# A change to a kernel

A Trainium2 kernel in Tile. Each change is traced through the code before it is run; then its result is given, and at the end why.

## The inputs

From the reference program:

~~~python
D_MODEL = 1024
BATCH = 1
SEQ = 512
DEPTH = 1
HEAD_DIM = 64
N_ATT_HEADS = 12
ATT_WIDTH = N_ATT_HEADS * HEAD_DIM
DILATED_PATTERNS = ((128, 1), (512, 4), (2048, 16))
ATT_BLOCK = 128
SSM_EXPAND = 2
SSM_INNER = SSM_EXPAND * D_MODEL
SSM_HEAD_DIM = 64
SSM_HEADS = SSM_INNER // SSM_HEAD_DIM
SSM_GROUPS = 8
SSM_STATE = 128
SSM_CONV = 4
SSM_CHUNK = 128
CONV_DIM = SSM_INNER + 2 * SSM_GROUPS * SSM_STATE
FFN_HIDDEN = 4 * D_MODEL
N_BRANCHES = 2
IN_SPLITS = (ATT_WIDTH, ATT_WIDTH, ATT_WIDTH, SSM_INNER, CONV_DIM, SSM_HEADS, N_BRANCHES * D_MODEL)
IN_PROJ_WIDTH = sum(IN_SPLITS)
RMS_EPS = 1e-6
D_MIX = D_MODEL
D_CONV = D_MIX // 2
D_RET = D_MIX - D_CONV
N_RET_HEADS = 4
RET_HEAD_DIM = D_RET // N_RET_HEADS
CONV_WIDTH = 31
CHUNK = 128
D_FF = ((8 * D_MODEL // 3 + 255) // 256) * 256
D_PLE = 256
ROPE_BASE = 10000.0
EPS = 1e-6
D_IN = 2 * D_CONV + 4 * D_RET
_drawn_inputs = setup_inputs
def setup_inputs(seed=0):
    out = dict(first_inputs(seed))
    for name, value in second_inputs(seed + 1).items():
        if name != "x":
            out[name + "_2"] = value
    return out
def setup_inputs(seed=0):
    import zlib
    import numpy as np
    out = dict(_drawn_inputs(seed))
    spreads = {}
    factors = {'b_gate': 8.0,
     'mix_pre_norm_2': 6.559,
     'conv_dw_b_2': 22.25,
     'conv_ln_w_2': 46.185,
     'conv_ln_b_2': 46.036,
     'mix_post_norm_2': 33.197,
     'ffn_pre_norm_2': 41.984,
     'ffn_post_norm_2': 174.815,
     'ple_post_norm_2': 200.0}
    for name, (base, spread) in spreads.items():
        noise = np.random.default_rng([zlib.crc32(name.encode()), seed]).standard_normal(out[name].shape)
        drawn = base * np.exp(spread * noise) if base else spread * noise
        out[name] = __import__('jax').numpy.asarray(drawn.astype(out[name].dtype))
    for name, factor in factors.items():
        out[name] = (out[name] * factor).astype(out[name].dtype)
    return out
~~~

## The kernel

This version passes the check below. Parts that the changes do not touch are left out, as marked.

~~~python
from contextlib import ExitStack
from types import SimpleNamespace
import concourse.bass as bass
import concourse.tile as tile
from concourse import mybir
from concourse._compat import with_exitstack
F32 = mybir.dt.float32
F32R = mybir.dt.float32r
AF = mybir.ActivationFunctionType
ALU = mybir.AluOpType
PSUM = bass.MemoryType.PSUM
P = 128
S = 512
D = 1024
NT = S // P
# ... lines 16 to 29 left out
def constants():
# ... lines 31 to 43 left out
    mult = ((delta >= 0) & (delta <= 128)) * 1 + ((delta >= 0) & (delta <= 512) & (delta % 4 == 0)) * 1 \
# ... lines 45 to 50 left out
    cos, sin = np.cos(ang).T.astype(f), np.sin(ang).T.astype(f)
# ... lines 52 to 61 left out
def kernel_body(
    ctx: ExitStack, tc: tile.TileContext,
    x, norm_mix_pre_w, w_in, b_gate, conv_w, conv_b, dt_bias, a_log, d_skip, ssm_norm_w,
    w_att_proj, w_ssm_proj, w_out, norm_mix_post_w, norm_ffn_pre_w, w_up, w_down,
# ... lines 66 to 69 left out
):
    nc = tc.nc
    act, dve, pool, pe, dma = nc.scalar, nc.vector, nc.gpsimd, nc.tensor, nc.sync
    const = ctx.enter_context(tc.tile_pool(name="const", bufs=1))
    wp = ctx.enter_context(tc.tile_pool(name="wp", bufs=1))
    wrp = ctx.enter_context(tc.tile_pool(name="wrp", bufs=2))
    wsp = ctx.enter_context(tc.tile_pool(name="wsp", bufs=6))
    nbp = ctx.enter_context(tc.tile_pool(name="nbp", bufs=2))
    smp = ctx.enter_context(tc.tile_pool(name="smp", bufs=4))
    psp = ctx.enter_context(tc.tile_pool(name="psp", bufs=8, space=PSUM))
    def ps_tile(name):
        return psp.tile([P, 512], F32, tag="ps", name=name)
    N = SimpleNamespace(extra=None, slots=0, pools=0)
# ... lines 83 to 104 left out
    def side(gen, delay=0.0, after=None):
        t = SimpleNamespace(gen=gen, ready=state.clock + delay, done=False, after=after)
        tasks.append(t)
        return t
    def require(*ts):
        for t in ts:
            while not t.done:
                live = [q for q in tasks if q.after is None or q.after.done]
                nxt = min(live, key=lambda q: q.ready)
                state.clock = max(state.clock, nxt.ready)
                run_stage(nxt)
    def free_size(ap):
        n = 1
# ... lines 118 to 130 stand in the diff
    c0_sb = const.tile([P, 3 * P + 32 + P + 16], F32, name="c0_sb")
    ident = c0_sb[:, 0:P]
    triu = c0_sb[:, P:2 * P]
    ones = c0_sb[:, 2 * P:3 * P]
    sel = const.tile([P, 32], F32R, name="sel")
    ones_r = const.tile([P, P], F32R, name="ones_r")
# ... lines 137 to 145 left out
    def norm_vec(v, name):
        t = nbp.tile([P, D], F32, tag="nb", name=name)
        dma.dma_start(t, bcast_rows(v, D))
        return t
    def slot(name):
        N.slots += 1
        if N.extra is not None and N.slots % 8 >= 6:
            return N.extra.tile([P, 2, 1024], F32R, tag="wx", name=name)
        return wsp.tile([P, 2, 1024], F32R, tag="ws", name=name)
    lo_eng = {"e": dve}
# ... lines 156 to 161 stand in the diff
            r = load()
            lo_eng["e"] = dve
            return r
        return f
    def load_fm(pieces, nk, name):
        raw = wrp.tile([P, 2048], F32, tag="wr", name=f"{name}r")
        width = sum(n for _, n in pieces)
        rv = raw[:, :nk * width].rearrange("p (k c) -> p k c", k=nk)
        c = 0
        for src, n in pieces:
            dma.dma_start(rv[:, :, c:c + n], src.rearrange("(k p) c -> p k c", p=P))
            c += n
        slots = []
        for m in range(width // P):
            s = slot(f"{name}s{m}")
            v = s[:, :, :nk * P].rearrange("p h (k c) -> p h k c", k=nk)
            split_weights(v[:, 0], v[:, 1], rv[:, :, m * P:(m + 1) * P])
            slots.append(v)
        return slots
    def load_tm(pieces, nk, per, name):
        raw = wrp.tile([P, 2048], F32, tag="wr", name=f"{name}r")
        width = sum(n for _, n in pieces)
        rv = raw[:, :nk * width].rearrange("p (k c) -> p k c", k=nk)
        c = 0
        for src, n in pieces:
            dma.dma_start(rv[:, :, c:c + n], src.rearrange("(k p) c -> p k c", p=P))
            c += n
        res = []
        for k in range(0, nk, per):
            m = min(per, nk - k)
            s = slot(f"{name}s{k}")
            v = s[:, :, :m * width].rearrange("p h (k c) -> p h k c", k=m)
            split_weights(v[:, 0], v[:, 1], rv[:, k:k + m, :])
            for j in range(m):
                res.append((v[:, 0, j, :], v[:, 1, j, :]))
        return res
    def fm_mm(ps, w, xf, ks, first=True, last=True, n0=0, n1=S):
        n = len(ks)
        for i, (kw, kx) in enumerate(ks):
            hi, lo = xf(kx, 0)[:, n0:n1], xf(kx, 1)[:, n0:n1]
            mm(ps[:, n0:n1], lhsT=w[:, 0, kw, :], rhs=hi, start=first and i == 0, stop=False)
# ... lines 203 to 216 stand in the diff
        dve.tensor_sub(dst[:, 1], src, dst[:, 0])
    units = []
    def unit(load, compute):
        units.append((load, compute))
    def step(fn):
        units.append((None, lambda _: fn()))
    AHEAD = 2
    def run_units():
        pend = []
        nxt = far = 0
        for i in range(len(units)):
# ... lines 228 to 233 left out
            while nxt <= min(far, len(units) - 1):
                pend.append(units[nxt][0]() if units[nxt][0] else None)
# ... lines 236 to 239 left out
    def rstd_of(parts, name):
        v = smp.tile([P, 1], F32, tag="ms", name=f"{name}v")
        if len(parts) == 2:
            dve.tensor_scalar(v, parts[0], parts[1], EPS, op0=ALU.add, op1=ALU.add)
        else:
            dve.tensor_scalar(v, parts[0], 1.0, EPS, op0=ALU.mult, op1=ALU.add)
# ... lines 246 to 248 left out
    def square_sum(src, junk, name):
        ss = smp.tile([P, 1], F32, tag="ss", name=f"{name}ss", bufs=8)
        act.activation(junk, src, AF.Square, scale=1.0 / 32.0, accum_out=ss)
        return ss
    def to_fm(src, u, t, name):
        for hf in range(2):
            ps = ps_tile(f"{name}{hf}")
            pv = ps.rearrange("p (k c) -> p k c", k=4)
            for k in range(4):
                tr(pv[:, k, :], src[:, (hf * 4 + k) * P:(hf * 4 + k + 1) * P], ident)
            sl = slice(hf * 4, hf * 4 + 4)
            act.copy(u[:, 0, sl, t * P:(t + 1) * P], pv)
            dve.tensor_sub(u[:, 1, sl, t * P:(t + 1) * P], pv, u[:, 0, sl, t * P:(t + 1) * P])
    def u_acc(u):
        return lambda k, hl: u[:, hl, k, :]
    up = ctx.enter_context(tc.tile_pool(name="up", bufs=1))
    spill = ctx.enter_context(tc.tile_pool(name="spill", bufs=1, space=bass.MemoryType.DRAM))
# ... lines 266 to 268 left out
    def next_u(name):
        return up.tile([P, 2, KD, S], F32R, tag="U", name=name)
    def pools(stack, *specs):
        for name, bufs, *rest in specs:
            kw = {"side": rest[0]} if rest else {}
            N.pools += 1
            setattr(N, name, stack.enter_context(tc.tile_pool(name=f"{name}_{N.pools}", bufs=bufs, **kw)))
    def ld(w, c, n, r0=0, nk=8, name=""):
        return lambda: load_fm([(w[r0:r0 + nk * P, c:c + n], n)], nk, name)
# ... lines 278 to 280 left out
    U = next_u("U1")
    XU = u_acc(U)
    u_ready = {}
# ... lines 284 to 327 left out
    x0p = x0s.enter_context(tc.tile_pool(name="x0", bufs=4, side="right"))
# ... lines 329 to 335 left out
    def first_norm(t):
        xn = x0p.tile([P, D], F32, tag="xn", name=f"xn_{t}", bufs=2)
        junk = x0p.tile([P, D], F32, tag="xj", name=f"xj_{t}", bufs=1)
        def gen():
# ... lines 340 to 344 left out
            if t == 0:
# ... lines 346 to 348 left out
                for h in range(2):
# ... lines 350 to 353 left out
                    sl = slice(4 * h, 4 * h + 4)
# ... lines 355 to 391 left out
        act.activation(e, ax, AF.Exp, scale=-1.0)
        dve.tensor_scalar(u1, e, 1.0, None, op0=ALU.add)
        act.activation(lu, u1, AF.Ln)
        act.activation(rr, lu, AF.Exp, scale=-1.0)
# ... lines 396 to 405 left out
        ps = ps_tile("dtps")
# ... lines 407 to 422 left out
    def v_first():
        def raw(name, rows, cols):
            r = wrp.tile([P, 2048], F32, tag="wr", name=f"{name}r")
            rv = r.rearrange("p (k c) -> p k c", k=4)
# ... lines 427 to 443 left out
        for j, (k0, nk) in enumerate(((0, 3), (3, 3), (6, 2))):
            r = x0p.tile([P, 864], F32, tag="wr1", name=f"wv2{j}r", bufs=3)
            rv = r[:, :nk * 288].rearrange("p (k c) -> p k c", k=nk)
# ... lines 447 to 452 left out
        pss = [ps_tile(f"v0_{t}") for t in range(NT)]
# ... lines 454 to 461 left out
        for j, rv in enumerate(rv1):
            nk = rv.shape[1]
# ... lines 464 to 477 left out
    def v_compute1(ws):
        for t in range(NT):
            ps = ps_tile(f"v1_{t}")
            tm_mm(ps[:, 0:288], ws, XU, t)
            act.copy(vT[:, t, 512:768], ps[:, 0:256])
            dve.tensor_copy(dtraw[:, t, :], ps[:, 256:288])
        v_end()
        held["dt"] = side(dt_math())
    w_v1 = v_first()
    unit(lambda: w_v1, v_compute1)
    AO = []
    slopes = alibi()
    OFF = [0, 128, 384, 768]
    def attention(qs, kk, kl, pr):
        ps_of = {}
        scs = []
        for e in range(2):
            h = 2 * pr + e
            G = scp.tile([P, 896], F32, tag="G", name=f"G{h}", bufs=1)
            dve.scalar_tensor_tensor(G, c1_sb[:, 0:896], -slopes[h], c1_sb[:, 896:1792], op0=ALU.mult, op1=ALU.add)
            sc = scp.tile([P, 1280], F32, tag=f"sc{e}", name=f"sc{h}", bufs=1)
            scs.append(sc)
            mx = smp.tile([P, NT], F32, tag="mx", name=f"mx{h}")
            ls = smp.tile([P, NT], F32, tag="ls", name=f"ls{h}")
            b0, b1, b2_ = (ps_tile(f"S{h}_{i}") for i in range(3))
            views = [b1[:, 384:512], b0[:, 0:256], b1[:, 0:384], b2_]
            for i in (1, 2, 0, 3):
                w = (i + 1) * P
                mm(views[i], lhsT=qs[e][:, i * P:(i + 1) * P], rhs=kk[e][:, 0:w], start=True, stop=False)
                mm(views[i], lhsT=qs[e][:, i * P:(i + 1) * P], rhs=kl[e][:, 0:w], start=False, stop=True)
            for i in (1, 2, 0, 3):
                w = (i + 1) * P
                dve.tensor_tensor_reduce(
                    out=sc[:, OFF[i]:OFF[i] + w], in0=views[i], in1=G[:, 384 - i * P:512], scale=0.125,
                    scalar=-3e38, op0=ALU.add, op1=ALU.max, accum_out=mx[:, i:i + 1])
            dve.tensor_scalar(mx, mx, -1.0, None, op0=ALU.mult)
            for i in range(NT):
                w = (i + 1) * P
                sl = sc[:, OFF[i]:OFF[i] + w]
                act.activation(sl, sl, AF.Exp, bias=mx[:, i:i + 1], accum_out=ls[:, i:i + 1])
            dve.reciprocal(ls, ls)
            for i in range(NT):
                w = (i + 1) * P
                sl = sc[:, OFF[i]:OFF[i] + w]
                dve.tensor_scalar(sl, sl, ls[:, i:i + 1], None, op0=ALU.mult)
            yield L_ATT[e]
        PTs = []
        for e in range(2):
            h = 2 * pr + e
            sc = scs[e]
            banks = [ps_tile(f"pt{h}_{b}") for b in range(3)]
            where = {0: (banks[0], 0), 1: (banks[1], 0), 2: (banks[2], 0), 3: (banks[1], 384)}
# ... lines 530 to 535 left out
            act.copy(PT[:, 0:512], banks[0])
            dve.tensor_copy(PT[:, 512:1024], banks[1])
            act.copy(PT[:, 1024:1280], banks[2][:, 0:256])
            PTs.append({0: PT[:, 0:512], 1: PT[:, 512:896], 2: PT[:, 1024:1280], 3: PT[:, 896:1024]})
            yield L_ATT[2 + e]
        po = ps_tile(f"o{pr}")
        for j in range(NT):
            for e in range(2):
                h = 2 * pr + e
                mm(po[64 * e:64 * e + 64, j * P:S], lhsT=vT[:, j, h * 64:(h + 1) * 64], rhs=PTs[e][j],
                   start=(j == 0), stop=(j == NT - 1))
        ao = N.aop.tile([P, 2, S], F32R, tag="ao", name=f"ao{pr}")
        split_fm(ao, po)
# ... lines 549 to 554 stand in the diff
            own = [slice(0, 64), slice(64, 128)]
            ps = ps_tile(f"q{pr}")
            fm_mm(ps, ws[0], XU, KK8)
            for e in range(2):
                act.copy(qs[e][own[e]], ps[own[e]])
                dve.tensor_sub(qs[e][own[1 - e]], ps[own[e]], qs[e][own[e]])
            ps = ps_tile(f"k{pr}")
            fm_mm(ps, ws[1], XU, KK8)
            for e in range(2):
                act.copy(kk[e][own[e]], ps[own[e]])
                act.copy(kk[e][own[1 - e]], ps[own[e]])
                dve.tensor_sub(kl[e][own[e]], ps[own[e]], kk[e][own[e]])
            held["att", pr] = side(attention(qs, kk, kl, pr), 3.0, held.get(("att", pr - 1)))
        return f
    for pr in range(6):
        unit(ld2((wi[:, Q0 + pr * P:Q0 + (pr + 1) * P], P), (wi[:, K0 + pr * P:K0 + (pr + 1) * P], P), f"wqk{pr}"),
             qk_compute(pr))
# ... lines 572 to 577 stand in the diff
                blk = kind * 8 + 2 * i + m
                if kind == 0:
                    t = N.gap.tile([P, S], F32, name=f"gt{blk}")
                else:
                    t = N.gp.tile([P, S], F32, tag="cv", name=f"gt{blk}")
                act.activation(t, ps, AF.Sigmoid, bias=b_gateT[:, blk:blk + 1])
                if kind == 0:
                    gt[blk] = t
                else:
                    dma.dma_start(gs_dram[2 * i + m], t)
# ... lines 588 to 593 stand in the diff
                fm_mm(ps, ws[m], lambda k, hl: AO[k][:, hl, :], [(k, k) for k in range(6)])
                t = gt[2 * i + m]
                dve.tensor_mul(t, ps, t)
                dma.dma_start(att_dram[2 * i + m], t)
        return f
    for i in range(4):
# ... lines 600 to 605 stand in the diff
        require(held["dt"])
        att.close()
        pools(ssd, ("yp", 8), ("accp", 1))
        N.ssm_acc = N.accp.tile([P, KD, S], F32, name="ssm_acc")
        pools(grp, ("gp", 2), ("g1", 1))
    step(open_ssd)
    Y = {}
    def conv_block(ps, blk, dst, name):
        acc = N.gp.tile([P, S], F32, tag="cv", name=f"cv{name}")
        act.activation(acc, ps, AF.Identity, scale=convT[:, 96 + blk:97 + blk], bias=conv_bT[:, blk:blk + 1])
        for j in range(1, 4):
            dve.scalar_tensor_tensor(acc[:, j:], ps[:, :S - j], convT[:, (3 - j) * 32 + blk:(3 - j) * 32 + blk + 1],
                                     acc[:, j:], op0=ALU.mult, op1=ALU.add)
        act.activation(dst, acc, AF.Silu)
    def ssd_group(g, xF, Bf, Cf, zs):
        gp, g1 = N.gp, N.g1
        hs = slice(4 * g, 4 * g + 4)
        xd = g1.tile([P, NT, 256], F32, tag="xd", name=f"xd{g}")
        xdd = g1.tile([P, 3, 256], F32, tag="xdd", name=f"xdd{g}")
        for cc in range(2):
            ps = ps_tile(f"xT{g}_{cc}")
# ... lines 627 to 630 left out
            p4 = ps.rearrange("p (c h q) -> p c h q", c=2, h=4)
            n = [P, 2, 4, 64]
            dve.tensor_tensor(xd[:, 2 * cc:2 * cc + 2].rearrange("p c (h q) -> p c h q", h=4), p4,
                              dt_sb[:, 2 * cc:2 * cc + 2, hs].unsqueeze(3).to_broadcast(n), op=ALU.mult)
            m = 2 - cc
            dve.tensor_tensor(xdd[:, 2 * cc:2 * cc + m].rearrange("p c (h q) -> p c h q", h=4), p4[:, 0:m],
                              wd[:, 2 * cc:2 * cc + m, hs].unsqueeze(3).to_broadcast([P, m, 4, 64]), op=ALU.mult)
# ... lines 638 to 641 left out
        act.copy(BT, pb[:, 0:384])
        pc = ps_tile(f"cb{g}")
        for c in range(NT):
            sl = slice(c * P, (c + 1) * P)
            mm(pc[:, sl], lhsT=Bf[:, sl], rhs=Cf[:, sl], start=True, stop=True)
        cbm = g1.tile([P, NT, P], F32, tag="cbm", name=f"cbm{g}")
        dve.tensor_tensor(cbm, pc.rearrange("p (c l) -> p c l", c=NT), triu.unsqueeze(1).to_broadcast([P, NT, P]),
                          op=ALU.mult)
        def decays(b):
            Ms, Cs = [], []
            for e in range(2):
                h = 4 * g + 2 * b + e
                pr_ = ps_tile(f"R{h}")
                mm(pr_, lhsT=sel[:, h:h + 1].to_broadcast([P, P]), rhs=A2, start=True, stop=True)
                dec = gp.tile([P, NT, P], F32, tag="dec", name=f"dec{h}")
                for c in range(NT):
                    act.activation(dec[:, c, :], pr_[:, c * P:(c + 1) * P], AF.Relu, scale=-1.0, bias=acs[:, c, h:h + 1])
                act.activation(dec, dec, AF.Exp, scale=-1.0)
# ... lines 660 to 664 left out
                Ms.append(M)
                Cs.append(Cp)
# ... lines 667 to 672 left out
        for c in range(3):
            mm(st[c], lhsT=BT[:, c * P:(c + 1) * P], rhs=xdd[:, c, :], start=True, stop=True)
        pv = g1.tile([P, 3, 4, 64], F32, tag="pv", name=f"pv{g}")
        n = [P, 4, 64]
        act.copy(pv[:, 0], st[0].rearrange("p (h q) -> p h q", h=4))
        for c in (1, 2):
            dve.tensor_tensor(pv[:, c], pv[:, c - 1], etot[:, c, hs].unsqueeze(2).to_broadcast(n), op=ALU.mult)
# ... lines 680 to 682 left out
        for b in range(2):
            Ms, Cs = nxt
            py = ps_tile(f"y{g}_{b}")
            for c in range(NT):
                for e in range(2):
                    hh = 2 * b + e
                    mm(py[64 * e:64 * e + 64, c * P:(c + 1) * P], lhsT=xd[:, c, hh * 64:(hh + 1) * 64],
                       rhs=Ms[e][:, c, :], start=True, stop=(c == 0))
                if c:
                    for e in range(2):
                        hh = 2 * b + e
                        mm(py[64 * e:64 * e + 64, c * P:(c + 1) * P], lhsT=pv[:, c - 1, hh, :],
# ... lines 695 to 699 left out
            dve.scalar_tensor_tensor(yb, xF[:, b, :], dskip[:, blk:blk + 1], py, op0=ALU.mult, op1=ALU.add)
            dve.tensor_mul(yb, yb, zs[:, b, :])
            ys.append(yb)
            yield L_SSD[2] if b == 0 else 0.0
        sq = [gp.tile([P, S], F32, tag=f"sq{b}", name=f"sq{g}_{b}", bufs=1) for b in range(2)]
        for b in range(2):
            act.activation(sq[b], ys[b], AF.Square)
# ... lines 707 to 709 left out
        split_fm(sr, sq[0])
        yield L_SSD[3]
        pn = ps_tile(f"gn{g}")
        mm(pn, lhsT=ones_r, rhs=sr[:, 0], start=True, stop=False)
        mm(pn, lhsT=ones_r, rhs=sr[:, 1], start=False, stop=True)
        rst = sq[1]
        act.activation(rst, pn, AF.Ln, scale=1.0 / 256.0, bias=eps_c[:, 0:1])
        act.activation(rst, rst, AF.Exp, scale=-0.5)
        for b in range(2):
            blk = 2 * g + b
            dve.scalar_tensor_tensor(ys[b], ys[b], ssm_wT[:, blk:blk + 1], rst, op0=ALU.mult, op1=ALU.mult)
            split_fm(yt[b], ys[b])
# ... lines 722 to 727 stand in the diff
                fm_mm(ps, ws[b], XU, KK8)
                conv_block(ps, 2 * g + b, xF[:, b, :], f"x{g}{b}")
            held["x"] = xF
# ... lines 731 to 736 stand in the diff
                fm_mm(ps, ws[j], XU, KK8)
                conv_block(ps, 16 + 8 * j + g, t, f"{nm}{g}")
                held[nm] = t
# ... lines 740 to 745 stand in the diff
                fm_mm(ps, ws[b], XU, KK8)
                act.activation(zs[:, b, :], ps, AF.Silu)
            held["ssd", g] = side(ssd_group(g, held["x"], held["B"], held["C"], zs), 0.0, held.get(("ssd", g - 1)))
# ... lines 749 to 754 stand in the diff
                fm_mm(ps, ws[m], lambda k, hl: Y[k][:, hl, :], KK8)
                act.copy(N.ssm_acc[:, 2 * i + m, :], ps)
        return f
    def gs_unit(i):
        unit(ld(wi, G0 + 1024 + 256 * i, 256, name=f"wgs{i}"), gate_compute(1, i))
    for g in range(GROUPS):
        unit(ld(wi, XBC0 + 256 * g, 256, name=f"wx{g}"), x_compute(g))
        unit(ld2((wi[:, B0 + g * P:B0 + (g + 1) * P], P), (wi[:, C0 + g * P:C0 + (g + 1) * P], P), f"wbc{g}"),
             bc_compute(g))
        if g == 4:
            gs_unit(0)
            for i in range(4):
                unit(ld(w_ssm_proj[0], 256 * i, 256, name=f"wsa{i}"), half_proj(i))
        unit(ld(wi, Z0 + 256 * g, 256, name=f"wz{g}"), z_compute(g))
    for i in range(1, 4):
        gs_unit(i)
    gts, outs, mxs, nts = ExitStack(), ExitStack(), ExitStack(), ExitStack()
    def open_mix():
        require(*[held["ssd", g] for g in range(4, 8)])
        grp.close()
        pools(outs, ("extra", 2, "right"))
        N.slots = 0
        pools(mxs, ("mixp", 8, "right"))
        pools(gts, ("gtp", 2))
    step(open_mix)
# ... lines 780 to 785 stand in the diff
                dma.dma_start(ga, att_dram[b])
                gs = N.gtp.tile([P, S], F32, tag="gs", name=f"gs{b}")
                dma.dma_start(gs, gs_dram[b])
                ps = ps_tile(f"sq{b}")
                fm_mm(ps, ws[m], lambda k, hl: Y[8 + k][:, hl, :], KK8)
                acc = N.ssm_acc[:, b, :]
                dve.tensor_add(acc, ps, acc)
                dve.tensor_mul(acc, acc, gs)
                dve.tensor_add(acc, acc, ga)
                mx = N.mixp.tile([P, 2, S], F32R, tag="mix", name=f"mix{b}")
                split_fm(mx, acc)
                MIX.append(mx)
        return f
    for i in range(4):
        unit(ld(w_ssm_proj[0], 256 * i, 256, r0=1024, name=f"wsb{i}"), ssm_proj(i))
    H = []
    def open_out():
        gts.close()
        ssd.close()
        ph1.close()
        hp = ctx.enter_context(tc.tile_pool(name="hp", bufs=1))
        for t in range(NT):
            H.append(hp.tile([P, D], F32, name=f"h{t}"))
            dma.dma_start(H[t], x_v[t])
        pools(nts, ("ntp", 2), ("op", 1))
        N.wpost, N.wpre = norm_vec(norm_mix_post_w, "wpost1"), norm_vec(norm_ffn_pre_w, "wpre1")
        N.U = next_u("U2")
    step(open_out)
    def load_half(w, r0, nk, half, name):
        def f():
            r = []
            for k in range(0, nk, 4):
                m = min(4, nk - k)
                rows = w[r0 + k * P:r0 + (k + m) * P]
                r += load_tm([(rows[:, half * 512:(half + 1) * 512], 512)], m, 2, f"{name}_{half}_{k}")
            return r
        return f
    def finish(t, o, ss, wpre, u, name):
        r = rstd_of(ss, f"{name}p{t}")
        dve.scalar_tensor_tensor(H[t], o, r[:, 0:1], H[t], op0=ALU.mult, op1=ALU.add)
        src = H[t]
        if wpre is not None:
            s2 = square_sum(H[t], o, f"{name}q{t}")
            r = rstd_of([s2], f"{name}q{t}")
            dve.scalar_tensor_tensor(o, H[t], r[:, 0:1], wpre, op0=ALU.mult, op1=ALU.mult)
            src = o
        yield LAT_PRE if wpre is not None else LAT_RES
        to_fm(src, u, t, f"{name}f{t}")
    def evac_tm(o, ss, ps, t, half, first, last, name):
        if t not in o:
            o[t] = N.op.tile([P, D], F32, tag=f"o{t}", name=f"{name}o{t}")
        hs = slice(half * 512, (half + 1) * 512)
        sl = o[t][:, hs]
        if last:
            junk = N.ntp.tile([P, 512], F32, tag="junk", name=f"{name}j{half}{t}")
        if first and last:
            ss[t, half] = square_sum(ps, junk, f"{name}{half}{t}")
            dve.tensor_mul(sl, ps, N.wpost[:, hs])
        elif first:
            act.copy(sl, ps)
        else:
            dve.tensor_add(sl, ps, sl)
            if last:
                ss[t, half] = square_sum(sl, junk, f"{name}{half}{t}")
                dve.tensor_mul(sl, sl, N.wpost[:, hs])
    LAT_PRE, LAT_RES = 8.5, 6.0
    TILE_ORDER = ((0, 0), (0, 1), (1, 0), (1, 1), (0, 2), (0, 3), (1, 2), (1, 3))
    def tm_layer(w, slices, xf, key, name, between=None, drop_extra=False):
        o, ss = {}, {}
        last = len(slices) - 1
        def comp(si, half):
            k0, nk = slices[si]
            def f(ws):
                for t in range(NT):
                    ps = ps_tile(f"{name}{si}_{half}_{t}")
                    tm_mm(ps, ws, xf, t, kx0=k0)
                    evac_tm(o, ss, ps, t, half, si == 0, False, name)
            return f
        def comp_last(ws):
            k0, nk = slices[last]
            for half, t in TILE_ORDER:
                ps = ps_tile(f"{name}{last}_{half}_{t}")
                tm_mm(ps, ws[half * nk:(half + 1) * nk], xf, t, kx0=k0)
                evac_tm(o, ss, ps, t, half, last == 0, True, name)
                if half == 1:
                    u_ready[key, t] = side(finish(t, o[t], [ss[t, 0], ss[t, 1]], N.wpre, N.U, name))
        for si, (k0, nk) in enumerate(slices):
            if between is not None:
                between(si)
            loads = [load_half(w, k0 * P, nk, half, f"{name}w{si}") for half in range(2)]
            if si < last:
                for half in range(2):
                    unit(loads[half], comp(si, half))
            else:
                def load_last():
                    r = loads[0]() + loads[1]()
                    if drop_extra:
                        N.extra = None
                    return r
                unit(load_last, comp_last)
    def split_run(slots, key, name, done=None):
        xf = u_acc(N.U)
        pss = [ps_tile(f"{name}{m}") for m in range(len(slots))]
        for n0 in (0, 256):
            require(*[u_ready[key, t] for t in range(n0 // P, n0 // P + 2)])
            for m, w in enumerate(slots):
                fm_mm(pss[m], w, xf, KK8, n0=n0, n1=n0 + 256)
# ... lines 893 to 921 stand in the diff
        if si == 0:
            unit(lambda: ld(w_up[0], 0, 256, name="wup0")() + ld(w_up[0], 256, 256, name="wup1")(), up_first)
        for i in range(*n):
            unit(ld(w_up[0], 256 * i, 256, name=f"wup{i}"), up_compute(i))
        if si == 3:
            step(next_ffn)
# ... lines 928 to 944 stand in the diff
        dma.dma_start(c2_sb, c2)
        N.COS, N.SIN = c2_sb[:, 0:512], c2_sb[:, 512:1024]
        N.DECT = [c2_sb[:, 1024 + h * P:1024 + (h + 1) * P] for h in range(4)]
        N.QDEC = [c2_sb[:, 1536 + h * P:1536 + (h + 1) * P] for h in range(4)]
        N.KDEC = [c2_sb[:, 2048 + h:2049 + h] for h in range(4)]
        N.u_cv = [N.cvp.tile([P, PADC + S], F32, name=f"ucv{b}") for b in range(4)]
        for b in range(4):
            dve.memset(N.u_cv[b][:, 0:PADC], 0.0)
        N.v2 = N.cvp.tile([P, NT, 512], F32, name="v2")
        N.pt = nbp.tile([P, D], F32, tag="nb", name="pt")
        dma.dma_start(N.pt.rearrange("p (t d) -> p t d", t=NT), p_2[0, 0].rearrange("(t p) d -> p t d", p=P))
# ... lines 956 to 961 left out
    def conv_taps():
# ... lines 963 to 968 left out
        for b in range(4):
# ... lines 970 to 972 left out
            act.activation(ps, u_cv[b][:, PADC:], AF.Identity, scale=wcol(PADC, b), bias=dw_bT[:, b:b + 1])
# ... lines 974 to 976 left out
            for k in range(n_dve):
                dve.scalar_tensor_tensor(ps, u_cv[b][:, k:k + S], wcol(k, b), ps, op0=ALU.mult, op1=ALU.add)
                if (k + 1) * NPT // n_dve > done:
                    kp = n_dve + done
                    if done == 0:
                        act.activation(accp, u_cv[b][:, kp:kp + S], AF.Identity, scale=wcol(kp, b))
                    else:
                        prod = temp("prod", f"prod{b}_{kp}")
                        act.activation(prod, u_cv[b][:, kp:kp + S], AF.Identity, scale=wcol(kp, b))
                        pool.tensor_add(accp, accp, prod)
# ... lines 987 to 992 left out
            elif b > 1:
                dve.tensor_add(sm, sm, cacc[b])
        yield 2.5
        ps = ps_tile("lnmu")
        mm(ps, lhsT=ones, rhs=sm, start=True, stop=True)
        sq = [temp(tag, f"lnsq{i}") for i, tag in enumerate(("accp", "prod", "prod"))]
        for b in range(4):
            dve.scalar_tensor_tensor(cacc[b], ps, -1.0 / 512.0, cacc[b], op0=ALU.mult, op1=ALU.add)
        for b in range(3):
            act.activation(sq[b], cacc[b], AF.Square)
        dve.tensor_add(sq[0], sq[0], sq[1])
        act.activation(sq[1], cacc[3], AF.Square)
# ... lines 1005 to 1007 left out
        ps = ps_tile("lnvar")
        mm(ps, lhsT=ones, rhs=sq[0], start=True, stop=True)
        act.activation(sq[1], ps, AF.Ln, scale=1.0 / 512.0, bias=eps_c[:, 0:1])
# ... lines 1011 to 1027 left out
        split_run([ws[m] for m in (0, 2, 1, 3)], "U3", "u2f", done)
    def u_second(ws):
        pss = []
# ... lines 1031 to 1057 left out
    def retention(h, q, k):
# ... lines 1059 to 1065 left out
        pss = ps_tile(f"rs{h}")
        for c in range(NT):
            sl = slice(c * P, (c + 1) * P)
# ... lines 1069 to 1088 left out
        for c in range(NT):
            sl = slice(c * P, (c + 1) * P)
# ... lines 1091 to 1099 left out
        mm(pn, lhsT=ones, rhs=sq, start=True, stop=True)
        act.activation(sq, pn, AF.Ln, scale=1.0 / 128.0, bias=eps_c[:, 0:1])
        act.activation(sq, sq, AF.Exp, scale=-0.5)
# ... lines 1103 to 1107 left out
        def f(ws):
            q = N.rqp.tile([P, S], F32, tag="rq", name=f"rq{h}")
            k = N.rqp.tile([P, S], F32, tag="rk", name=f"rk{h}")
            for j, dst in enumerate((q, k)):
                ps = ps_tile(f"rqk{h}_{j}")
                fm_mm(ps, ws[j], u_acc(N.U), KK8)
                rotary(dst, ps, f"{h}{j}")
            if h == 3:
                held["pT"] = side(pp_transpose())
            held["ret", h] = side(retention(h, q, k), L_RET[0], held.get(("ret", h - 1)))
        return f
    def hg_compute(i):
        def f(ws):
            for m in range(2):
                h = 2 * i + m
                ps = ps_tile(f"hg{h}")
                fm_mm(ps, ws[m], u_acc(N.U), KK8)
                sg = N.rqp.tile([P, S], F32, tag="hg", name=f"hg{h}")
                act.activation(sg, ps, AF.Silu)
                held["hg", h] = sg
# ... lines 1128 to 1141 left out
        N.pT = [ux[:, :, k, :] for k in range(2)]
# ... lines 1143 to 1148 left out
    def pp_compute(ws):
        require(held["pT"])
        pT = N.pT
        for half in range(2):
            hs = slice(half * 512, (half + 1) * 512)
# ... lines 1154 to 1161 left out
        N.wpost, N.wpre = norm_vec(mix_post_norm_2, "wpost3"), norm_vec(ffn_pre_norm_2, "wpre3")
        N.U = next_u("U4")
# ... lines 1164 to 1168 left out
        def f():
            r = []
            for half in range(2):
                r += load_tm([(wo2[r0:r0 + 512, half * 512:(half + 1) * 512], 512)], 4, 2, f"wo2{r0}_{half}")
            return r
        return f
    def wo2_ret(ws):
        xf = lambda k, hl: YR[k][:, hl, :]
# ... lines 1177 to 1205 left out
        N.slots = 0
        pools(f2, ("rp2", 12), ("rtp2", 2))
    def gated(pg, pu, m):
        rt = N.rtp2.tile([P, S], F32, tag="rt2", name=f"rt2_{m}")
# ... lines 1210 to 1216 left out
    def gu_first(ws):
        pss = split_run(ws, "U4", "guf")
# ... lines 1219 to 1222 left out
        def f(ws):
            pg = ps_tile(f"gg{m}")
            fm_mm(pg, ws[0], u_acc(N.U), KK8)
            pu = ps_tile(f"gu{m}")
            fm_mm(pu, ws[1], u_acc(N.U), KK8)
            gated(pg, pu, m)
        return f
    def pp_load():
        N.pp = [N.rp2.tile([P, D], F32, tag="r2", name=f"pp{t}") for t in range(NT)]
# ... lines 1232 to 1234 left out
        N.wpost, N.wpre = norm_vec(ffn_post_norm_2, "wpost4"), None
        N.U = next_u("U5")
# ... lines 1237 to 1245 left out
    tm_layer(w_ffn_down_2[0], [(0, 8), (8, 8), (16, 6)], lambda k, hl: R2[k][:, hl, :], "U5", "d2",
             between=gu_between)
# ... lines 1248 to 1250 left out
        N.wpost = norm_vec(ple_post_norm_2, "wpost5")
    step(open_ple)
    def ple_compute(ws):
        for half, t in TILE_ORDER:
# ... lines 1255 to 1259 left out
            for c0_, c1_ in (((512, 768), (768, 1024)) if end else ((half * 512, (half + 1) * 512),)):
# ... lines 1261 to 1263 left out
                sl = o5[t][:, c0_:c1_]
                act.activation(sl, ps[:, 0:c1_ - c0_], AF.Sigmoid)
                dve.tensor_mul(sl, sl, N.pp[t][:, c0_:c1_])
                junk = N.ntp.tile([P, 512], F32, tag="junk", name=f"plej{c0_}{t}")
# ... lines 1268 to 1272 left out
                    s01 = smp.tile([P, 1], F32, tag="ss", name="s01", bufs=8)
# ... lines 1274 to 1289 left out
def kernel(**inputs):
# ... lines 1291 to 1299 left out
    for name, a in given.items():
        arrays[f"in_{name}_dram"] = a
        args.append(nc.dram_tensor(f"in_{name}_dram", a.shape, _mybir.dt.from_np(a.dtype), kind="ExternalInput").ap())
    for i, (shape, dtype) in enumerate(_OUTS):
        dt = _mybir.dt.from_np(_np.dtype(dtype))
        args.append(nc.dram_tensor(f"out_{i}_dram", shape, dt, kind="ExternalOutput").ap())
# ... lines 1306 to 1310 left out
~~~

## The check

Each version is built for the chip and then run in the instruction-level simulator with its race detector on. The run must end, and the outputs must be finite and agree with the reference within bounds. A version can fail by a data race, a semaphore race, a deadlock, NaN or inf, wrong values, a read of memory that it has not written, or a refusal by the build. The simulator fills memory that was never written with NaN and refuses most reads of bytes that still belong to an earlier tile. Tile gives a tile its slot at its first write; tiles of one tag take their slots in the order in which the code first writes them, while other ready work may be reordered; a deadlock over slots is found when the kernel is built.

## Change 1, to the kernel above

~~~diff
--- before.py
+++ after.py
@@ -118,13 +118,13 @@
         for d in ap.shape[1:]:
             n *= d
         return n
-    def mm(o, lhsT, rhs, start, stop):
+    def mm(o, lhsT, rhs, start, stop, shared=False):
         n, m = free_size(o), free_size(lhsT)
         if lhsT.dtype == F32R:
             cost(max(n, 256) / 2400.0)
         else:
             cost(max(4 * n, 256) / 2400.0 * (0.55 if m <= 64 else 1.0))
-        pe.matmul(o, lhsT=lhsT, rhs=rhs, start=start, stop=stop)
+        pe.matmul(o, lhsT=lhsT, rhs=rhs, start=start, stop=stop, skip_group_check=shared)
     def tr(o, i, idn):
         cost(0.109)
         pe.transpose(o, i, idn)
@@ -156,6 +156,9 @@
     def split_weights(dst_hi, dst_lo, src):
         act.copy(dst_hi, src)
         lo_eng["e"].tensor_sub(dst_lo, src, dst_hi)
+    def split_negated(dst_hi, dst_lo, src):
+        act.activation(dst_hi, src, AF.Copy, scale=-1.0)
+        dve.scalar_tensor_tensor(dst_lo, src, -1.0, dst_hi, op0=ALU.mult, op1=ALU.subtract)
     def lo_on_pool(load):
         def f():
             lo_eng["e"] = pool
@@ -203,14 +206,14 @@
             mm(ps[:, n0:n1], lhsT=w[:, 0, kw, :], rhs=lo, start=False, stop=False)
             mm(ps[:, n0:n1], lhsT=w[:, 1, kw, :], rhs=hi, start=False, stop=last and i == n - 1)
             poll()
-    def tm_mm(ps, ws, xf, t, kx0=0, first=True, last=True):
+    def tm_mm(ps, ws, xf, t, kx0=0, first=True, last=True, shared=False):
         n = len(ws)
         for i, (hi, lo) in enumerate(ws):
             xh = xf(kx0 + i, 0)[:, t * P:(t + 1) * P]
             xl = xf(kx0 + i, 1)[:, t * P:(t + 1) * P]
-            mm(ps, lhsT=xh, rhs=hi, start=first and i == 0, stop=False)
-            mm(ps, lhsT=xh, rhs=lo, start=False, stop=False)
-            mm(ps, lhsT=xl, rhs=hi, start=False, stop=last and i == n - 1)
+            mm(ps, lhsT=xh, rhs=hi, start=first and i == 0, stop=False, shared=shared)
+            mm(ps, lhsT=xh, rhs=lo, start=False, stop=False, shared=shared)
+            mm(ps, lhsT=xl, rhs=hi, start=False, stop=last and i == n - 1, shared=shared)
             poll()
     def split_fm(dst, src):
         act.copy(dst[:, 0], src)
@@ -549,6 +552,7 @@
         AO.append(ao)
     def qk_compute(pr):
         def f(ws):
+            behind()
             qs = [qkp.tile([P, S], F32R, tag=f"qs{e}", name=f"qs{pr}_{e}") for e in range(2)]
             kk = [qkp.tile([P, S], F32R, tag=f"kk{e}", name=f"kk{pr}_{e}") for e in range(2)]
             kl = KL[pr % 2]
@@ -572,6 +576,7 @@
     gt = {}
     def gate_compute(kind, i):
         def f(ws):
+            behind()
             for m in range(2):
                 ps = ps_tile(f"g{kind}{i}_{m}")
                 fm_mm(ps, ws[m], XU, KK8)
@@ -588,6 +593,7 @@
         return f
     def att_proj(i):
         def f(ws):
+            behind()
             require(*[held["att", pr] for pr in range(6)])
             for m in range(2):
                 ps = ps_tile(f"ap{i}_{m}")
@@ -600,6 +606,31 @@
         unit(ld(wi, G0 + 256 * i, 256, name=f"wga{i}"), gate_compute(0, i))
     for i in range(4):
         unit(ld(w_att_proj[0], 256 * i, 256, nk=6, name=f"wap{i}"), att_proj(i))
+    def quarters(w, k0, nk):
+        v = w[k0 * P:(k0 + nk) * P].rearrange("(j h p) c -> h p j c", h=2, p=P)
+        return {(i, j): v[i][:, :, 512 * j:512 * j + 512] for i in range(2) for j in range(2)}
+    def weight_sums(w, k0, nk, name):
+        B = quarters(w, k0, nk)
+        T = {}
+        for i in (1, 3, 2, 4):
+            t = spill.tile([nk // 2 * P, 512], F32, name=f"{name}t{i}")
+            T[i] = t.rearrange("(j p) c -> p j c", p=P)
+        def copy(i, src):
+            return [lambda: dma.dma_start(T[i], src)]
+        def add(i, src):
+            return [lambda j=j: pool.dma_start(T[i][:, j:j + 2], src[:, j:j + 2], accum_op=ALU.add)
+                    for j in range(0, nk // 2, 2)]
+        ops = (copy(1, B[0, 0]) + copy(3, B[1, 1]) + add(1, B[0, 1]) + add(3, B[0, 1]) + copy(2, T[1])
+               + add(2, B[1, 1]) + copy(4, T[2]) + add(4, B[1, 0]))
+        return B, T, ops
+    dn_sums = [weight_sums(w_down[0], 8 * s, 8, f"dn{s}") for s in range(4)]
+    background = []
+    for a, b in ((0, 1), (2, 3)):
+        for x, y in zip(dn_sums[a][2], dn_sums[b][2]):
+            background += [x, y]
+    def behind():
+        if background:
+            background.pop(0)()
     ssd = ExitStack()
     grp = ExitStack()
     def open_ssd():
@@ -722,6 +753,7 @@
             Y[blk] = yt[b]
     def x_compute(g):
         def f(ws):
+            behind()
             xF = N.gp.tile([P, 2, S], F32, tag="xF", name=f"xF{g}")
             for b in range(2):
                 ps = ps_tile(f"px{g}_{b}")
@@ -731,6 +763,7 @@
         return f
     def bc_compute(g):
         def f(ws):
+            behind()
             for j, nm in enumerate("BC"):
                 t = N.gp.tile([P, S], F32, tag=nm, name=f"{nm}{g}")
                 ps = ps_tile(f"p{nm}{g}")
@@ -740,6 +773,7 @@
         return f
     def z_compute(g):
         def f(ws):
+            behind()
             zs = N.gp.tile([P, 2, S], F32, tag="zs", name=f"zs{g}")
             for b in range(2):
                 ps = ps_tile(f"pz{g}_{b}")
@@ -749,6 +783,7 @@
         return f
     def half_proj(i):
         def f(ws):
+            behind()
             require(*[held["ssd", g] for g in range(4)])
             for m in range(2):
                 ps = ps_tile(f"sp{i}_{m}")
@@ -780,6 +815,7 @@
     MIX = []
     def ssm_proj(i):
         def f(ws):
+            behind()
             for m in range(2):
                 b = 2 * i + m
                 ga = N.gtp.tile([P, S], F32, tag="ga", name=f"ga{b}")
@@ -893,29 +929,108 @@
                 if done and n0:
                     done(m, pss)
         return pss
-    tm_layer(w_out[0], [(0, 8)], lambda k, hl: MIX[k][:, hl, :], "U2", "wo")
+    tm_layer(w_out[0], [(0, 8)], lambda k, hl: MIX[k][:, hl, :], "U2", "wo", drop_extra=True)
+    def load_q(src, nk, name, negated=False):
+        def f():
+            raw = wrp.tile([P, 2048], F32, tag="wr", name=f"{name}r")
+            rv = raw[:, :nk * 512].rearrange("p (k c) -> p k c", k=nk)
+            dma.dma_start(rv, src)
+            res = []
+            for k in range(0, nk, 2):
+                m = min(2, nk - k)
+                sl = slot(f"{name}s{k}")
+                v = sl[:, :, :m * 512].rearrange("p h (k c) -> p h k c", k=m)
+                (split_negated if negated else split_weights)(v[:, 0], v[:, 1], rv[:, k:k + m, :])
+                res += [(v[:, 0, j, :], v[:, 1, j, :]) for j in range(m)]
+            return res
+        return f
+    XI = {"A11": 0, "A12": 1, "A22": 2, "s3": 3, "s1": 4, "s2": 5, "s4": 6}
+    def pair_operands(q, name):
+        dve.tensor_sub(q[:, 4:6], q[:, 1:2].to_broadcast([P, 2, 256]), q[:, 0:4:3])
+        dve.tensor_sub(q[:, 6], q[:, 0], q[:, 5])
+        dve.tensor_sub(q[:, 7], q[:, 2], q[:, 6])
+        X = N.xp.tile([P, 2, 7, 256], F32R, tag="X", name=name)
+        for a, b, n in ((0, 0, 1), (1, 2, 6)):
+            act.copy(X[:, 0, a:a + n], q[:, b:b + n])
+            dve.tensor_sub(X[:, 1, a:a + n], q[:, b:b + n], X[:, 0, a:a + n])
+        return X
+    PRODUCTS = (("n1", "A11", "B11", "x", ((0, 0, -1),)), ("p2", "A12", "B21", "v", ((0, 0, 1),)),
+                ("p5", "s1", "t1", "y", ((1, 1, 1),)), ("p3", "s4", "B22", "y", ((0, 1, 1),)),
+                ("p6", "s2", "t2", "x", ((0, 1, 1),)), ("p7", "s3", "t3", "x", ((1, 1, 1),)),
+                ("p4", "A22", "t4", "x", ((1, 0, -1),)))
+    LAST_OF = {(0, 0): "p2", (0, 1): "p6", (1, 0): "p4", (1, 1): "p7"}
+    def tm_strassen(w, sums, slices, pairs, key, name, between):
+        o, ss = {}, {}
+        last = len(slices) - 1
+        seen = set()
+        def product(si, prod, banks):
+            pname, a, _, bank, uses = prod
+            idx = XI[a]
+            k0, nk = slices[si]
+            def f(ws):
+                fresh = (si, bank) not in banks
+                if fresh:
+                    banks[si, bank] = [ps_tile(f"{name}{si}{bank}{tt}") for tt in range(2)]
+                for tt in range(2):
+                    ps = banks[si, bank][tt]
+                    tm_mm(ps, ws, lambda k, hl: pairs[k0 // 2 + k][:, hl, idx], tt, first=fresh, shared=True)
+                    for rh, ch, sign in uses:
+                        t = 2 * rh + tt
+                        if t not in o:
+                            o[t] = N.op.tile([P, D], F32, tag=f"o{t}", name=f"{name}o{t}")
+                        hs = slice(512 * ch, 512 * ch + 512)
+                        sl = o[t][:, hs]
+                        if (t, ch) not in seen:
+                            seen.add((t, ch))
+                            if sign > 0:
+                                act.copy(sl, ps)
+                            else:
+                                act.activation(sl, ps, AF.Copy, scale=-1.0)
+                        elif sign > 0:
+                            dve.tensor_add(sl, ps, sl)
+                        else:
+                            dve.tensor_sub(sl, sl, ps)
+                        if si == last and LAST_OF[rh, ch] == pname:
+                            junk = N.ntp.tile([P, 512], F32, tag="junk", name=f"{name}j{ch}{t}")
+                            ss[t, ch] = square_sum(sl, junk, f"{name}{ch}{t}")
+                            dve.tensor_mul(sl, sl, N.wpost[:, hs])
+                            if (t, 1 - ch) in ss:
+                                u_ready[key, t] = side(finish(t, o[t], [ss[t, 0], ss[t, 1]], N.wpre, N.U, name))
+            return f
+        for si, (k0, nk) in enumerate(slices):
+            between(si)
+            B, T, _ = sums[si]
+            banks = {}
+            for prod in PRODUCTS:
+                wn = prod[2]
+                src = B[int(wn[1]) - 1, int(wn[2]) - 1] if wn[0] == "B" else T[int(wn[1])]
+                unit(load_q(src, nk // 2, f"{name}w{si}{prod[0]}", prod[0] in ("n1", "p4")), product(si, prod, banks))
     ffn = ExitStack()
-    R = {}
-    def relu_sq(ps, m):
-        rt = N.rtp.tile([P, S], F32, tag="rt", name=f"rt{m}")
-        act.activation(rt, ps, AF.Relu)
-        dve.tensor_mul(rt, rt, ps)
-        r = N.rp.tile([P, 2, S], F32R, tag="r", name=f"r{m}")
-        split_fm(r, rt)
-        R[m] = r
+    XP = {}
+    def relu_sq(pss, i):
+        q = N.qp.tile([P, 8, 256], F32, tag="q", name=f"q{i}")
+        for j, ps in enumerate(pss):
+            sl = q[:, 2 * j:2 * j + 2].rearrange("p a c -> p (a c)")
+            act.activation(sl, ps, AF.Relu)
+            act.activation(sl, sl, AF.Square)
+        XP[i] = pair_operands(q, f"x{i}")
     def open_ffn():
         mxs.close()
-        pools(ffn, ("rp", 12), ("rtp", 2))
+        outs.close()
+        pools(ffn, ("xp", 4), ("qp", 2))
     def up_first(ws):
         open_ffn()
-        for m, ps in enumerate(split_run(ws, "U2", "upf")):
-            relu_sq(ps, m)
+        pss = split_run(ws, "U2", "upf")
+        for i in range(2):
+            relu_sq(pss[2 * i:2 * i + 2], i)
     def up_compute(i):
         def f(ws):
+            pss = []
             for m in range(2):
                 ps = ps_tile(f"up{i}_{m}")
                 fm_mm(ps, ws[m], u_acc(N.U), KK8)
-                relu_sq(ps, 2 * i + m)
+                pss.append(ps)
+            relu_sq(pss, i)
         return f
     def up_between(si):
         n = {0: (2, 5), 1: (5, 9), 2: (9, 13), 3: (13, 16)}[si]
@@ -928,17 +1043,15 @@
     def next_ffn():
         N.wpost, N.wpre = norm_vec(norm_ffn_post_w, "wpost2"), norm_vec(mix_pre_norm_2, "wpre2")
         N.U = next_u("U3")
-    tm_layer(w_down[0], [(8 * s, 8) for s in range(4)], lambda k, hl: R[k][:, hl, :], "U3", "dn", between=up_between,
-             drop_extra=True)
+    DN = [(8 * s, 8) for s in range(4)]
+    tm_strassen(w_down[0], dn_sums, DN, XP, "U3", "dn", up_between)
     w2 = w_in_2[0]
     b2, b2t = ExitStack(), ExitStack()
     PADC = CONV2 - 1
     YC, YR = {}, {}
     def open_b2():
         ffn.close()
-        N.extra = None
         nts.close()
-        outs.close()
         pools(b2, ("yrp", 8))
         pools(b2t, ("c2p", 1), ("cvp", 1), ("rqp", 2), ("rt1", 2))
         c2_sb = N.c2p.tile([P, 2052], F32, name="c2_sb")
~~~

### Trace

1. The diff, hunk by hunk.
 - `mm` and `tm_mm` gain `shared`, passed to `pe.matmul` as `skip_group_check`.
 - `split_negated` writes an F32R hi/lo pair of the negated weight.
 - `behind()` is called at the top of nine unit kinds and pops one closure from `background`.
 - `quarters` and `weight_sums` build four DRAM sums T1..T4 per slice in `spill`, by `dma` copies and `pool` accumulating DMAs.
 - w_out's layer gets `drop_extra=True`.
 - `load_q`, `pair_operands` and `tm_strassen` replace the w_down layer, using pools `xp` (tag X, 4) and `qp` (tag q, 2) and PSUM banks x, v, y under tag ps.
 - `outs.close()` moves from `open_b2` to `open_ffn`, and `N.extra = None` leaves `open_b2`.

2. Operand algebra. `relu_sq` puts block 2i at q0 (tokens 0..255) and q1 (256..511), and block 2i+1 at q2, q3. So q0=A11, q1=A21, q2=A12, q3=A22. `q[:, 0:4:3]` selects 0 and 3, giving q4=A21-A11 and q5=A21-A22; then q6=A11-A21+A22 and q7=A12-q6. The copies `(0,0,1),(1,2,6)` give X0=q0 and X1..6=q2..7, which matches `XI`. Both hi and lo of all seven planes are written.

3. Weight algebra. `(j h p) c -> h p j c` gives B[h, column half], and h is the parity of the block, matching step 2. The ops give T1=B11+B12, T3=B22+B12, T2=T1+B22, T4=T2+B21.

4. Products. Is each output quarter right?
 - C11: n1 puts -A11B11 in x and subtracts it; p2 adds A12B21. Correct.
 - C12: y after p3 is s1T1+s4B22; x after p6 is -A11B11+s2T2. All A21 and A22 terms cancel, A11B11 cancels, and A11B12+A12B22 remains.
 - C22: p5 contributes s1T1. After p7, x is -A21B11+A22(B11+B12+B22). The sum is A21B12+A22B22.
 - C21: p4 adds -A22T4 to x, leaving -A21B11-A22B21, subtracted. Correct.
 `n1` and `p4` are exactly the two loaded through `split_negated`: hi=-src rounded, lo=(-src)-hi.

5. First writes into `o`. Slice 0: (0,0) by n1 with scale -1, (1,1) by p5, (0,1) by p3, (1,0) by p4 with scale -1. Middle slices add or subtract. In slice 3, `LAST_OF` names p2, p6, p7 and p4, each the last user of its quarter. `finish` starts when the other half is in `ss`: for t=0,1 at p6, for t=2,3 at p4. `next_ffn` ran in `between(3)`, so `N.wpost` and `N.U` are the new ones.

6. PSUM accumulation after a read. For x, n1 uses start=True on i=0 for both tt, because `fresh` is fixed before the tt loop. p6, p7 and p4 use start=False after an evacuation. The Trainium skill's PSUM page says ScalarE and VectorE neither set nor clear the written bits and that a synchronised mid-group read is allowed. No other tile shares the bank: `ps_tile` is 512 fp32, 2 KiB. Tile orders the read and the following matmul.

7. PSUM slots. Per slice x, v and y take 2 each, 6 of 8. v is free after p2 and y after p3. In slice 3, `to_fm` of finished tiles may claim two at a time while x holds 2; six slots can still turn over. No closed wait.

8. X slots. `up_first` writes X0, X1 and `(2,5)` writes X2, X3, X4 before slice 0 reads X0..X3: five tiles on four slots. Does it deadlock? X4's first write waits for X0's release, which needs slice 0's products, later in code. Those need X0..X3, weights, PSUM and `o`, none of which depends on X4. q4 stays held, but q5 is coded after slice 0 and has q3's slot. Tile may issue other ready work past X4's copy. X5 follows X4 in tag order and is coded after slice 0. The middle trip repeats with X8 against slice 1; the last, X13..X15, needs no extra. No cycle.

9. Is the DRAM work complete before use? Each slice has 4 copies and 4 adds of 2 DMAs, 12 ops; four slices make 48. Calls: qk 6, gate kind 0 4, att_proj 4, x/bc/z 24, half_proj 4, gate kind 1 4, ssm_proj 4, in all 50. Two calls are spare, so all are issued before w_down loads. The zip keeps each slice's own order.

10. Accumulate hazards. The skill's DMA page says an accumulate reads its destination and writes later with nothing holding the bytes, so the earlier DMA's semaphore must be waited for. `add(1)` writes T1 after `copy(1)`; `copy(2, T[1])` reads it after; `add(2)` follows. Each is an overlap on one DRAM tile that Tile tracks, on alternating queues. The two j pieces are disjoint. Accumulation issued from GpSimd is the required path, and both dtypes are F32.

11. Closures: `i` and `src` are parameters of `copy` and `add`, and j is bound as a default, so late binding does no harm.

12. Loads. `load_q` gets nk=4, so raw is 4*512=2048 columns, two `slot`s of two planes and four (hi, lo) pairs. `pairs[k0 // 2 + k]` spans 4 pairs per slice, up to 15.

13. Extra pool. w_out's `load_last` takes its 8 slots and then sets `N.extra` to None; loads run in unit order, so up and down loads use only wsp. `mxs.close()` precedes `outs.close()`, the reverse of opening on the right side.

14. Space. New ffn: 4*14336+2*8192=73728 B. Old: 12*4096+2*2048=53248 B, plus 16384 for extra, 69632. Growth is 4096 B. Const contents are partly left out, so the total cannot be formed.

15. Operands. VectorE ops take at most one PSUM input (`tensor_sub(sl, sl, ps)`); GpSimd touches only DRAM here; matmuls are F32R on both sides.

16. Weighing. No certain fault appears. The riskiest accesses are X4's write, closed by the independence of slice 0's products in step 8, and x's continued accumulation, closed by `first=fresh` with its own bank. The 4 KiB growth is the residual doubt. The forecast is a pass.

Verdict before the run: it passes the check (chance of passing: 77 in 100).

### Result

The version passed the check. It also gave the right result on a Trainium2 chip.

## Why change 1 passed

A near version produced NaN or inf:

~~~text
NonfiniteError: dn2t2_427 has 262144 nan elements, 100%
~~~

From that version to this one:

~~~diff
--- before.py
+++ after.py
@@ -553,4 +553,5 @@
     def qk_compute(pr):
         def f(ws):
+            behind()
             qs = [qkp.tile([P, S], F32R, tag=f"qs{e}", name=f"qs{pr}_{e}") for e in range(2)]
             kk = [qkp.tile([P, S], F32R, tag=f"kk{e}", name=f"kk{pr}_{e}") for e in range(2)]
@@ -576,4 +577,5 @@
     def gate_compute(kind, i):
         def f(ws):
+            behind()
             for m in range(2):
                 ps = ps_tile(f"g{kind}{i}_{m}")
@@ -592,4 +594,5 @@
     def att_proj(i):
         def f(ws):
+            behind()
             require(*[held["att", pr] for pr in range(6)])
             for m in range(2):
@@ -813,4 +816,5 @@
     def ssm_proj(i):
         def f(ws):
+            behind()
             for m in range(2):
                 b = 2 * i + m
~~~

The weakest point is a count: `behind()` pops one closure per call, and nothing drains what is left in `background`. Each `weight_sums` yields 12 closures, so four slices give 48. The passing version makes 6 (`qk_compute`) + 8 (`gate_compute`, both kinds) + 4 (`att_proj`) + 24 (`x_compute`, `bc_compute`, `z_compute` over eight groups) + 4 (`half_proj`) + 4 (`ssm_proj`) = 50 calls. The list empties in the second `ssm_proj`, before any w_down load.

The near version lacks `behind()` in `qk_compute`, `gate_compute`, `att_proj` and `ssm_proj`: 22 calls fewer, 28 left. Those cover the 24 closures of slices 0 and 1, plus only `copy(1, B[0, 0])` and `copy(3, B[1, 1])` of slices 2 and 3. `copy(2, T[1])` of slice 2 is never issued, so its T2 is never written. `load_q` for p6 reads it: the message's `dn2t2` has 262144 NaN elements, exactly the 512 by 512 tile, 100%. T1 and T3 of slice 2 would hold only a copy without the adds.

The rule comes from the code (one pop per call, no drain) and from the check, which fills unwritten memory with NaN.

The trace in hindsight. The forecast was right. Step 9 decided it: 48 ops against 50 calls, recounted and correct, and the near version's 28 calls show the same count failing.

Step 1's "nine unit kinds" holds only if the two kinds of `gate_compute` are counted apart; the diff adds the call to eight functions: `qk_compute`, `gate_compute`, `att_proj`, `x_compute`, `bc_compute`, `z_compute`, `half_proj`, `ssm_proj`.

Step 8 names one middle trip, but there are two: `(9, 13)` also writes X12 as a fifth tile, against slice 2, and the same argument covers it.

Step 14's total rested on left-out lines; the build settles the space doubt. Step 8's and step 7's doubts over X and PSUM slots are settled by the built program, and the step 6 accumulation after evacuation by the right result in the simulator and on the chip.

To carry over. When DMA work is queued in a list and popped one per call from other units, count the closures against the calls made before the first reader; a list not emptied by then can leave memory unwritten or without its adds.
